# A change to a kernel

A Trainium2 kernel in Tile for eight cores. Each change is traced through the code before it is run; then its result is given, and at the end why.

## The inputs

From the reference program:

~~~python
D_MODEL = 1024
BATCH = 1
SEQ = 256
DEPTH = 1
D_MIX = D_MODEL
D_CONV = D_MIX // 2
D_ATTN = D_MIX - D_CONV
CONV_WIDTH = 3
ATTN_HEADS = 8
HEAD_DIM = D_ATTN // ATTN_HEADS
MOBA_BLOCK = 256
MOBA_TOPK = 3
Q_CHUNK = 128
D_PROJ = 3 * D_CONV + 3 * D_ATTN
PEER_HEADS = 8
PEER_NKEYS = 128
PEER_N = PEER_NKEYS * PEER_NKEYS
PEER_DKEY = 256
PEER_TOPK = 16
PEER_CHUNK = 128
EPS = 1e-6
NEG = -1e30
kernel_name = "hymba_conv_moba_peer_block"
_drawn_inputs = setup_float32
def setup_float32(seed: int = 0) -> dict:
    key = jax.random.key(0)
    ks = jax.random.split(key, 16)
    f32 = jnp.float32
    nrm = lambda k, shape, sc: jax.random.normal(k, shape, f32) * sc
    gain = lambda k, n: 1.0 + 0.02 * jax.random.normal(k, (DEPTH, n), f32)
    return {
        "x": jax.random.normal(ks[0], (BATCH, SEQ, D_MODEL), f32),
        "norm_mix_g": gain(ks[1], D_MODEL),
        "w_in": nrm(ks[2], (DEPTH, D_MODEL, D_PROJ), D_MODEL ** -0.5),
        "conv_w": nrm(ks[3], (DEPTH, CONV_WIDTH, D_CONV), CONV_WIDTH ** -0.5),
        "norm_conv_out_g": gain(ks[4], D_CONV),
        "norm_attn_out_g": gain(ks[5], D_ATTN),
        "w_out": nrm(ks[6], (DEPTH, D_MIX, D_MODEL), D_MIX ** -0.5),
        "norm_ffn_g": gain(ks[7], D_MODEL),
        "peer_w_query": nrm(ks[8], (DEPTH, D_MODEL, PEER_HEADS * PEER_DKEY), D_MODEL ** -0.5),
        "peer_sub_keys1": nrm(ks[9], (DEPTH, PEER_HEADS, PEER_NKEYS, PEER_DKEY // 2), (PEER_DKEY // 2) ** -0.5),
        "peer_sub_keys2": nrm(ks[10], (DEPTH, PEER_HEADS, PEER_NKEYS, PEER_DKEY // 2), (PEER_DKEY // 2) ** -0.5),
        "peer_down": nrm(ks[11], (DEPTH, PEER_N, D_MODEL), D_MODEL ** -0.5),
        "peer_up": nrm(ks[12], (DEPTH, PEER_N, D_MODEL), 0.5),
        "final_norm_g": 1.0 + 0.02 * jax.random.normal(ks[13], (D_MODEL,), f32),
    }
def setup_float32(seed=0):
    import zlib
    import numpy as np
    out = dict(_drawn_inputs(seed))
    spreads = {}
    factors = {}
    for name, (base, spread) in spreads.items():
        noise = np.random.default_rng([zlib.crc32(name.encode()), seed]).standard_normal(out[name].shape)
        drawn = base * np.exp(spread * noise) if base else spread * noise
        out[name] = __import__('jax').numpy.asarray(drawn.astype(out[name].dtype))
    for name, factor in factors.items():
        out[name] = (out[name] * factor).astype(out[name].dtype)
    return out
def setup_inputs():
    return {k: jnp.asarray(v).astype(jnp.bfloat16) for k, v in setup_float32(0).items()}
~~~

## The kernel

This version passes the check below. Lines that stand in the diff are not repeated here, as marked.

~~~python
import numpy as np
from concourse import mybir, bass
G8 = [list(range(8))]
A = mybir.AluOpType
AF = mybir.ActivationFunctionType
BF = mybir.dt.bfloat16
F32 = mybir.dt.float32
U32 = mybir.dt.uint32
I32 = mybir.dt.int32
X = mybir.AxisListType.X
EPS = 1e-6
NEG = -1e30
def input_shard_spec():
# ... lines 14 to 19 stand in the diff
        "peer_sub_keys2": (None, c, None, None),
        "peer_down": (None, c, None),
        "peer_up": (None, c, None),
    }
def kernel(tc, ins, outs):
    nc = tc.nc
    V, S, P, T = nc.vector, nc.scalar, nc.gpsimd, nc.tensor
    out = outs[0]
    with tc.sbuf_pool(name="sb", bufs=1) as pool, tc.psum_pool(name="ps", bufs=2) as pp:
        def sb(name, shape, dt=BF, tag=None):
            return pool.tile(list(shape), dt, name=name, tag=tag or name)
        def psD(name="psd", dt=F32, n=512):
            return pp.tile([128, n], dt, name=name, tag="D")
        def psS(name="pss", dt=F32, n=512):
            return pp.tile([128, n], dt, name=name, tag="S")
        def psG(name="psg", dt=F32, n=512):
# ... lines 36 to 50 stand in the diff
        for s, base in enumerate([1536, 2048, 2560, 512, 1024, 0]):
            nc.sync.dma_start(
                out=w[:, :, s, :],
                in_=wi[:, bass.ds(pid * 64 + base, 64)].rearrange("(a p) f -> p a f", p=128),
# ... lines 55 to 85 stand in the diff
        V.tensor_scalar(identf[:], dmat[:], 128.0, None, A.is_equal)
        ident = sb("ident", [128, 128])
        V.tensor_copy(ident[:], identf[:])
        d16 = sb("d16", [128, 128], I32)
        V.tensor_scalar(d16[:], dmat[:], 15, None, A.bitwise_and)
        m16 = sb("m16", [128, 128], F32)
        V.tensor_scalar(m16[:], d16[:], 0.0, None, A.is_equal)
        cmask = sb("cmask", [128, 128])
        V.tensor_scalar(cmask[:], dmat[:], 128.0, NEG, A.is_gt, A.mult)
        onesf = sb("onesf", [128, 128], F32)
# ... lines 96 to 113 stand in the diff
        P.iota(iorep[:], pattern=[[1, 128], [0, 16]], base=0, channel_multiplier=0, allow_small_or_imprecise_dtypes=True)
# ... lines 115 to 163 stand in the diff
            S.activation(rstd[:], lnx[:], AF.Exp, scale=-0.5)
            diag = sb("diag", [128, 2, 128], F32)
            rps = psS("rps")
            for tt in range(2):
                V.tensor_scalar(diag[:, tt, :], identf[:], rstd[:, tt : tt + 1], None, A.mult)
# ... lines 169 to 217 stand in the diff
            for k in range(8):
                T.matmul(bps[0:64, 0:256], w[:, k, 5, :], xT[:, k, :], start=(k == 0), stop=(k == 7))
            hS = sb("hS", [64, 256], F32)
            u = sb("u", [64, 258], F32)
            V.memset(u[:, 0:2], 0.0)
            cS = sb("cS", [64, 256], F32)
            bS = sb("bS", [64, 256], F32)
# ... lines 225 to 290 stand in the diff
            ktp = psS("ktp", BF, 1024)
            kyT = sb("kyT", [128, 2, 128])
# ... lines 293 to 304 stand in the diff
            vt = sb("vt", [128, 2, 2, 16], F32)
# ... lines 306 to 312 stand in the diff
                A.bitwise_and, A.bitwise_or,
            )
            for tt in range(2):
                for hf in range(2):
                    i = tt * 2 + hf
                    V.max(vt[:, tt, hf, 0:8], sE[:, i, :])
            for tt in range(2):
                for hf in range(2):
                    i = tt * 2 + hf
                    V.match_replace(tmp[:, i, :], vt[:, tt, hf, 0:8], sE[:, i, :], -3.0e38)
            for tt in range(2):
# ... lines 324 to 333 stand in the diff
            NC = 76
            cand = sb("cand", [128, 2, NC], F32)
            code = sb("code", [128, 2, NC], U32)
            vd4 = vd[:].rearrange("p (a b) k -> p a b k", a=2)
            off = 0
            for k0, k1, n2 in ((0, 1, 16), (1, 4, 8), (4, 16, 3)):
                n1 = k1 - k0
                sh = [128, 2, n1, n2]
                for dst, src, op in ((cand, vd4, A.add), (code, cd[:], A.bitwise_or)):
                    V.tensor_tensor(
                        dst[:, :, off : off + n1 * n2].rearrange("p a (b c) -> p a b c", b=n1),
                        src[:, :, 0, k0:k1].unsqueeze(3).broadcast_to(sh),
                        src[:, :, 1, 0:n2].unsqueeze(2).broadcast_to(sh),
                        op,
                    )
                off += n1 * n2
            cm = sb("cm", [128, 2, NC], F32)
            V.scalar_tensor_tensor(cm[:].bitcast(U32), cand[:].bitcast(U32), 0xFFFFC000, code[:], A.bitwise_and, A.bitwise_or)
            cm2 = sb("cm2", [128, 2, NC], F32)
            tv = sb("tv", [128, 2, 16], F32)
            for tt in range(2):
                V.max(tv[:, tt, 0:8], cm[:, tt, :])
            for tt in range(2):
                V.match_replace(cm2[:, tt, :], tv[:, tt, 0:8], cm[:, tt, :], -3.0e38)
            for tt in range(2):
                V.max(tv[:, tt, 8:16], cm2[:, tt, :])
            pk = sb("pk", [128, 16, 2, 3])
            tb = sb("tb", [128, 2, 16], F32)
            V.tensor_scalar(tb[:].bitcast(U32), tv[:].bitcast(U32), 0xFFFFC000, 0x2000, A.bitwise_and, A.bitwise_or)
            dd = sb("dd", [128, 2, 16], F32)
            V.tensor_tensor(dd[:], tb[:], tb[:, :, 0:1].broadcast_to([128, 2, 16]), A.subtract)
            th = sb("th", [128, 2, 16], F32)
            S.activation(th[:], dd[:], AF.Tanh, scale=0.5)
            ci = sb("ci", [128, 2, 2, 16], U32)
            V.tensor_scalar(ci[:, :, 0, :], tv[:].bitcast(U32), 7, 0x7F, A.logical_shift_right, A.bitwise_and)
            V.tensor_scalar(ci[:, :, 1, :], tv[:].bitcast(U32), 0x7F, None, A.bitwise_and)
            V.tensor_copy(pk[:, :, :, 0:2].rearrange("p k a q -> p a q k"), ci[:])
            den = sb("den", [128, 2, 16], F32)
            V.tensor_scalar(den[:], th[:], -1.0, 1.0, A.mult, A.add)
            rden = sb("rden", [128, 2, 16], F32)
            V.reciprocal(rden[:], den[:])
            ee = sb("ee", [128, 2, 16], F32)
            V.scalar_tensor_tensor(ee[:], th[:], 1.0, rden[:], A.add, A.mult)
            zz = sb("zz", [128, 2], F32)
# ... lines 378 to 401 stand in the diff
                for q in range(3):
                    lhs = ev3[:].rearrange("p r (k z) -> p (r k) z", z=6)[:, :, tt * 3 + q]
                    T.matmul(slp[:, q * 16 : q * 16 + 16], lhs, selc[:], start=True, stop=True)
                hk = sb(f"hk{tt}", [128, 3, 16])
                V.tensor_copy(hk[:].rearrange("p a b -> p (a b)"), slp[:, 0:48])
                eq1 = sb(f"eq1{tt}", [128, 128, 16], tag="eq1")
                av = sb(f"av{tt}", [128, 128, 16], tag=("t1", "av1")[tt])
                bv = sb(f"bv{tt}", [128, 128, 16], tag=("t0", "t2")[tt])
                bc = lambda q: hk[:, q, :].unsqueeze(1).broadcast_to([128, 128, 16])
                V.tensor_tensor(bv[:], iorep[:], bc(1), A.is_equal)
                V.tensor_tensor(eq1[:], iorep[:], bc(0), A.is_equal)
                V.tensor_tensor(av[:], eq1[:], bc(2), A.mult)
                gs = sb(f"gs{tt}", [128, 128, 16], tag=("t3", "gs1")[tt])
                for j4 in range(4):
                    gp = psG("gp")
                    for j in range(4):
                        jj = 4 * j4 + j
                        T.matmul(gp[:, j * 128 : j * 128 + 128], bv[:, :, jj], av[:, :, jj], start=True, stop=True)
                    dst = gs[:, :, 4 * j4 : 4 * j4 + 4].rearrange("p i j -> p j i")
                    src = gp[:].rearrange("p (j i) -> p j i", j=4)
                    if j4 % 2:
                        V.tensor_copy(dst, src)
# ... lines 424 to 454 stand in the diff
                fr = psS("fr")
                T.matmul(fr[:, 0:1], m16[:], fsq[:], start=True, stop=True)
                fl = sb(f"fl{tt}", [128, 1], F32)
                frs = sb(f"frs{tt}", [128, 1], F32)
                S.activation(fl[:], fr[:, 0:1], AF.Ln, bias=eps[:], scale=1.0 / 1024)
                S.activation(frs[:], fl[:], AF.Exp, scale=-0.5)
                fo.append(sb(f"fo{tt}", [128, 128]))
                V.scalar_tensor_tensor(fo[tt][:], fp[:, 0:128], frs[:, 0:1], gfin[:], A.mult, A.mult)
                send(evf[tt][:], fo[tt][:], repeat="R (b p) f -> S (R p) (b f)", sizes={"p": 16, "b": 8})
                nc.sync.dma_start(out=out[0, tt * 128 : tt * 128 + 128, :], in_=evf[tt][:])
~~~

## The check

Each version is built for the chip and then run in the instruction-level simulator with its race detector on. The run must end, and the outputs must be finite and agree with the reference within bounds. A version can fail by a data race, a semaphore race, a deadlock, NaN or inf, wrong values, a read of memory that it has not written, or a refusal by the build. The simulator fills memory that was never written with NaN and refuses most reads of bytes that still belong to an earlier tile. Tile gives a tile its slot at its first write; tiles of one tag take their slots in the order in which the code first writes them, while other ready work may be reordered; a deadlock over slots is found when the kernel is built.

## Change 1, to the kernel above

~~~diff
--- before.py
+++ after.py
@@ -14,6 +14,9 @@
     c = ("core_a", "core_b", "hbm")
     return {
         "conv_w": (None, None, c),
+        "norm_ffn_g": (None, c),
+        "norm_attn_out_g": (None, c),
+        "norm_conv_out_g": (None, c),
         "w_out": (None, None, c),
         "peer_w_query": (None, None, c),
         "peer_sub_keys1": (None, c, None, None),
@@ -36,15 +39,19 @@
             return pp.tile([128, n], dt, name=name, tag="G")
         def psO(name="pso", dt=F32, n=512):
             return pp.tile([128, n], dt, name=name, tag="O")
+        SY, DA = mybir.DependencyClass.Sync, mybir.DependencyReason.DATA
+        def gate(later, first):
+            tc.add_manual_dep(later.ins, first.ins.name, mybir.DependencyInfo(SY, DA), reason="pace the weight loads")
         xs = sb("xs", [128, 2, 1024], tag="t0")
         x = ins["x"][0]
-        nc.sync.dma_start(out=xs[:, 0, :], in_=x[0:128, :])
-        nc.scalar.dma_start(out=xs[:, 1, :], in_=x[128:256, :])
-        grow = sb("grow", [24, 128])
-        nc.scalar.dma_start(out=grow[0:8, :], in_=ins["norm_mix_g"][0].rearrange("(a b) -> a b", a=8))
-        nc.scalar.dma_start(out=grow[8:16, :], in_=ins["norm_ffn_g"][0].rearrange("(a b) -> a b", a=8))
-        nc.scalar.dma_start(out=grow[16:24, 0:64], in_=ins["norm_attn_out_g"][0].rearrange("(a b) -> a b", a=8))
-        nc.scalar.dma_start(out=grow[16:24, 64:128], in_=ins["norm_conv_out_g"][0].rearrange("(a b) -> a b", a=8))
+        for h in range(2):
+            for tt in range(2):
+                (nc.sync, nc.scalar)[tt].dma_start(
+                    out=xs[:, tt, h * 512 : h * 512 + 512], in_=x[tt * 128 : tt * 128 + 128, h * 512 : h * 512 + 512]
+                )
+        grow = sb("grow", [8, 128])
+        nc.scalar.dma_start(out=grow[:], in_=ins["norm_mix_g"][0].rearrange("(a b) -> a b", a=8))
+        S.preload_act_table_set("natural_log_exp_and_others")
         pid = nc.sync.partition_id()
         wi = ins["w_in"][0]
         w = sb("w", [128, 8, 6, 64], tag="t3")
@@ -55,31 +62,42 @@
             )
         cw = sb("cw", [64, 3])
         nc.sync.dma_start(out=cw[:], in_=ins["conv_w"][0].rearrange("k c -> c k"))
-        wo = sb("wo", [128, 8, 128])
-        wod = ins["w_out"][0]
-        nc.sync.dma_start(out=wo[0:64], in_=wod[512:1024, :].rearrange("(a p) f -> p a f", p=64))
-        nc.sync.dma_start(out=wo[64:128], in_=wod[0:512, :].rearrange("(a p) f -> p a f", p=64))
+        gsm = sb("gsm", [128, 3])
+        nc.sync.dma_start(out=gsm[:, 0:1], in_=ins["norm_ffn_g"][0].unsqueeze(1))
+        nc.sync.dma_start(out=gsm[0:64, 1:2], in_=ins["norm_attn_out_g"][0].unsqueeze(1))
+        nc.sync.dma_start(out=gsm[0:64, 2:3], in_=ins["norm_conv_out_g"][0].unsqueeze(1))
         xsl = sb("xsl", [128, 2, 128])
         nc.sync.dma_start(out=xsl[:], in_=x[:, bass.ds(pid * 128, 128)].rearrange("(a p) f -> p a f", p=128))
+        wo = sb("wo", [64, 2, 8, 128], tag="gs1")
+        wod = ins["w_out"][0]
+        nc.sync.dma_start(out=wo[:, 1], in_=wod[0:512, :].rearrange("(a p) f -> p a f", p=64))
+        nc.sync.dma_start(out=wo[:, 0], in_=wod[512:1024, :].rearrange("(a p) f -> p a f", p=64))
         keys = sb("keys", [128, 2, 128])
         nc.sync.dma_start(out=keys[:, 0, :], in_=ins["peer_sub_keys1"][0, 0])
         nc.sync.dma_start(out=keys[:, 1, :], in_=ins["peer_sub_keys2"][0, 0])
         dn = [sb(f"dn{i}", [128, 2, 1024]) for i in range(8)]
         dnd = ins["peer_down"][0].rearrange("(a p) f -> p a f", p=128)
-        for i in range(8):
-            nc.sync.dma_start(out=dn[i][:], in_=dnd[:, 2 * i : 2 * i + 2, :])
-        wq = sb("wq", [128, 8, 256])
-        nc.sync.dma_start(out=wq[:], in_=ins["peer_w_query"][0].rearrange("(a p) f -> p a f", p=128))
+        wq = sb("wq", [128, 8, 256], tag="t2")
         up = sb("up", [128, 16, 1024])
         upd = ins["peer_up"][0].rearrange("(a p) f -> p a f", p=128)
-        for i in range(8):
-            nc.sync.dma_start(out=up[:, 2 * i : 2 * i + 2, :], in_=upd[:, 2 * i : 2 * i + 2, :])
+        def load_dn(i):
+            return nc.sync.dma_start(out=dn[i][:], in_=dnd[:, 2 * i : 2 * i + 2, :])
+        def load_up(i):
+            return nc.sync.dma_start(out=up[:, 2 * i : 2 * i + 2, :], in_=upd[:, 2 * i : 2 * i + 2, :])
+        load_dn(0)
+        nc.sync.dma_start(out=wq[:], in_=ins["peer_w_query"][0].rearrange("(a p) f -> p a f", p=128))
+        g1 = [load_dn(1), load_dn(2)]
+        g2 = [load_dn(i) for i in (3, 4, 5, 6, 7)] + [load_up(i) for i in (0, 1, 2)]
         gfin = sb("gfin", [128, 128])
+        gfd = ins["final_norm_g"].rearrange("(b f) -> b f", b=8)
         for b in range(8):
-            nc.sync.dma_start(
-                out=gfin[16 * b : 16 * b + 16, :],
-                in_=ins["final_norm_g"][128 * b : 128 * b + 128].unsqueeze(0).broadcast_to([16, 128]),
-            )
+            g2.append(nc.sync.dma_start(out=gfin[16 * b : 16 * b + 16], in_=gfd[b : b + 1].broadcast_to([16, 128])))
+        g3 = [load_up(i) for i in (3, 4, 5, 6, 7)]
+        wz = sb("wz", [128, 256])
+        V.memset(wz[:], 0.0)
+        for i in range(14):
+            wps = psO("wps")
+            T.matmul(wps[:, 0:256], wz[:, 0:128], wz[:], start=True, stop=True)
         dmat = sb("dmat", [128, 128], I32)
         P.iota(dmat[:], pattern=[[1, 128]], base=128, channel_multiplier=-1)
         identf = sb("identf", [128, 128], F32)
@@ -96,18 +114,8 @@
         V.memset(onesf[:], 1.0)
         eps = sb("eps", [128, 1], F32)
         V.memset(eps[:], EPS)
-        blk = sb("blk", [128, 2])
-        V.memset(blk[:], 0.0)
-        V.memset(blk[0:64, 0:1], 1.0)
-        V.memset(blk[64:128, 1:2], 1.0)
         onec = sb("onec", [128, 1])
         V.memset(onec[:], 1.0)
-        blki = sb("blki", [16, 128], I32)
-        P.iota(blki[:], pattern=[[1, 2], [0, 64]], base=0, channel_multiplier=1)
-        blkj = sb("blkj", [16, 128], I32)
-        V.tensor_scalar(blkj[:], blki[:], 1, None, A.bitwise_and)
-        blk16 = sb("blk16", [16, 128], F32)
-        V.tensor_scalar(blk16[:], blkj[:], 0.0, None, A.is_equal)
         iow = sb("iow", [128, 4, 128], I32)
         P.iota(iow[:], pattern=[[0, 4], [1, 128]], base=0, channel_multiplier=0)
         iorep = sb("iorep", [128, 128, 16])
@@ -115,49 +123,54 @@
         voff = sb("voff", [128, 2, 2], F32)
         V.memset(voff[:], 0.0)
         V.memset(voff[:, :, 0:1], 0.25)
-        xpad = [sb(f"xpad{i}", [128, 1152]) for i in range(2)]
-        for i in range(2):
-            P.memset(xpad[i][:], 0.0)
+        idpad = sb("idpad", [128, 1024])
+        P.memset(idpad[:], 0.0)
         pidv = nc.vector.partition_id()
         selc = sb("selc", [128, 16])
         V.tensor_copy(selc[:], ident[:, bass.ds(pidv * 16, 16)])
-        every1 = sb("every1", [128, 8, 256])
-        rows1 = sb("rows1", [16, 256], F32)
+        V.tensor_copy(idpad[:, bass.ds(pidv * 128, 128)], ident[:])
+        evC = sb("evC", [64, 8, 256])
+        evA = sb("evA", [64, 8, 256])
+        rowsC = sb("rowsC", [8, 256], F32)
+        rowsA = sb("rowsA", [8, 256], F32)
         xg = sb("xg", [128, 8, 256])
         rows2 = sb("rows2", [8, 256], F32)
-        xown = sb("xown", [128, 8, 2, 16])
         ev3 = sb("ev3", [128, 8, 96])
         ge = [sb(f"ge{i}", [128, 8, 256]) for i in range(2)]
-        red = [sb(f"red{i}", [128, 8, 128]) for i in range(2)]
+        red = [[sb(f"red{i}{n}", [128, 8, 64]) for n in range(2)] for i in range(2)]
         evf = [sb(f"evf{i}", [128, 1024]) for i in range(2)]
-        bufs = [every1, rows1, xg, rows2, xown, ev3, *ge, *red, *evf]
-        with tc.collective(replica_groups=G8, shared_outs=[b[:] for b in bufs], sems=12) as cc:
+        bufs = [evC, evA, rowsC, rowsA, xg, rows2, ev3, *ge, *red[0], *red[1], *evf]
+        with tc.collective(replica_groups=G8, shared_outs=[b[:] for b in bufs], sems=len(bufs)) as cc:
             sems = list(cc.sems)
             def send(dst, src, **kw):
                 s = sems.pop(0)
                 inc = cc.remote_dma_broadcast_einops(dst, src, remote_sem=s, **kw)
                 cc.wait_inc(s, inc, acquire=[dst])
             gps = psS("gps", BF, 1024)
-            T.transpose(gps[:, 0:24], grow[:], ident[0:24, 0:24])
-            gT = sb("gT", [128, 24], F32)
-            V.tensor_copy(gT[:], gps[:, 0:24])
+            T.transpose(gps[:, 0:8], grow[:], ident[0:8, 0:8])
+            gT = sb("gT", [128, 8], F32)
+            V.tensor_copy(gT[:], gps[:, 0:8])
+            gf = sb("gf", [128, 3], F32)
+            V.tensor_copy(gf[:], gsm[:])
             xT = sb("xT", [128, 8, 256], tag="t1")
             for h in range(2):
-                pt = psD("xtp", BF, 1024)
-                pv = pt[:].rearrange("p (k t) -> p k t", k=4)
-                for tt in range(2):
-                    for k in range(4):
-                        kk = 4 * h + k
-                        T.transpose(pv[:, k, tt * 128 : tt * 128 + 128], xs[:, tt, kk * 128 : kk * 128 + 128], ident[:])
-                if h == 0:
-                    V.tensor_tensor(xT[:, 0:4, :], pv, gT[:, 0:4].unsqueeze(2).broadcast_to([128, 4, 256]), A.mult)
-                else:
-                    for k in range(4):
-                        S.activation(xT[:, 4 + k, :], pv[:, k, :], AF.Copy, scale=gT[:, 4 + k : 5 + k])
+                for c in range(2):
+                    pt = (psD if c == 0 else psG)("xtp", BF, 1024)
+                    pv = pt[:, 0:512].rearrange("p (k t) -> p k t", k=2)
+                    kk = 4 * h + 2 * c
+                    for tt in range(2):
+                        for k in range(2):
+                            T.transpose(pv[:, k, tt * 128 : tt * 128 + 128], xs[:, tt, (kk + k) * 128 : (kk + k) * 128 + 128], ident[:])
+                    if c == 0:
+                        V.tensor_tensor(xT[:, kk : kk + 2, :], pv, gT[:, kk : kk + 2].unsqueeze(2).broadcast_to([128, 2, 256]), A.mult)
+                    else:
+                        for k in range(2):
+                            S.activation(xT[:, kk + k, :], pv[:, k, :], AF.Copy, scale=gT[:, kk + k : kk + k + 1])
             ssq = sb("ssq", [128, 2], F32)
-            junk = sb("junk", [128, 1024])
-            for tt in range(2):
-                S.activation(junk[:], xs[:, tt, :], AF.Square, accum_out=ssq[:, tt : tt + 1])
+            junk = sb("junk", [128, 1024], tag="ob1")
+            junk2 = sb("junk2", [128, 1024], tag="ob0")
+            S.activation(junk[:], xs[:, 0, :], AF.Square, accum_out=ssq[:, 0:1])
+            V.tensor_tensor_reduce(junk2[:], xs[:, 1, :], xs[:, 1, :], 1.0, 0.0, A.mult, A.add, ssq[:, 1:2])
             lnx = sb("lnx", [128, 2], F32)
             rstd = sb("rstd", [128, 2], F32)
             S.activation(lnx[:], ssq[:], AF.Ln, bias=eps[:], scale=1.0 / 1024)
@@ -169,49 +182,55 @@
                 T.matmul(rps[:, tt * 128 : tt * 128 + 128], onesf[:], diag[:, tt, :], start=True, stop=True)
             rx = sb("rx", [128, 256], F32)
             V.tensor_copy(rx[:], rps[:, 0:256])
+            rs8 = sb("rs8", [128, 2], F32)
+            V.tensor_scalar(rs8[:], rstd[:], 0.125, None, A.mult)
             qk = psG("qk")
             for k in range(8):
                 T.matmul(qk[:, 0:256], w[:, k, 0:2, :], xT[:, k, :], start=(k == 0), stop=(k == 7))
             qT = sb("qT", [64, 256])
             kT = sb("kT", [64, 256])
-            V.tensor_tensor(qT[:], qk[0:64, 0:256], rx[0:64, :], A.mult)
+            S.activation(qT[:], qk[0:64, 0:256], AF.Copy)
             V.tensor_tensor(kT[:], qk[64:128, 0:256], rx[64:128, :], A.mult)
-            vps = psO("vps")
-            for tt in range(2):
-                for k in range(8):
-                    T.matmul(vps[:, tt * 64 : tt * 64 + 64], xT[:, k, tt * 128 : tt * 128 + 128], w[:, k, 2, :], start=(k == 0), stop=(k == 7))
-            vv = sb("vv", [128, 2, 64])
-            for tt in range(2):
-                S.activation(vv[:, tt, :], vps[:, tt * 64 : tt * 64 + 64], AF.Copy, scale=rstd[:, tt : tt + 1])
-            mT = sb("mT", [128, 256])
+            mA = sb("mA", [64, 256])
             rmax = sb("rmax", [128, 2], F32)
             nb = sb("nb", [128, 2], F32)
             rsum = sb("rsum", [128, 2], F32)
             rinv = sb("rinv", [128, 2], F32)
             pr = sb("pr", [128, 2, 256])
             pn = sb("pn", [128, 2, 256])
-            sps = psG("sps")
-            for qt in range(2):
+            spt = [psG("sps0"), psO("sps1")]
+            for qt in (1, 0):
                 n = 128 * (qt + 1)
-                sv = sps[:, qt * 256 : qt * 256 + n]
+                sv = spt[qt][:, 0:n]
                 T.matmul(sv, qT[:, qt * 128 : qt * 128 + 128], kT[:, 0:n], start=True, stop=False)
-                T.matmul(sps[:, qt * 256 + n - 128 : qt * 256 + n], ident[:], cmask[:], start=False, stop=True)
+                T.matmul(spt[qt][:, n - 128 : n], ident[:], cmask[:], start=False, stop=True)
                 V.reduce_max(rmax[:, qt : qt + 1], sv, axis=X)
-                V.tensor_scalar(nb[:, qt : qt + 1], rmax[:, qt : qt + 1], -0.125, None, A.mult)
-                S.activation(pr[:, qt, 0:n], sv, AF.Exp, bias=nb[:, qt : qt + 1], scale=0.125, accum_out=rsum[:, qt : qt + 1])
+                V.scalar_tensor_tensor(nb[:, qt : qt + 1], rmax[:, qt : qt + 1], -1.0, rs8[:, qt : qt + 1], A.mult, A.mult)
+                S.activation(pr[:, qt, 0:n], sv, AF.Exp, bias=nb[:, qt : qt + 1], scale=rs8[:, qt : qt + 1], accum_out=rsum[:, qt : qt + 1])
                 V.reciprocal(rinv[:, qt : qt + 1], rsum[:, qt : qt + 1])
                 V.tensor_scalar(pn[:, qt, 0:n], pr[:, qt, 0:n], rinv[:, qt : qt + 1], None, A.mult)
+            vps = psS("vps")
+            for tt in range(2):
+                for k in range(8):
+                    T.matmul(vps[:, tt * 64 : tt * 64 + 64], xT[:, k, tt * 128 : tt * 128 + 128], w[:, k, 2, :], start=(k == 0), stop=(k == 7))
+            vv = sb("vv", [128, 2, 64])
+            for tt in range(2):
+                S.activation(vv[:, tt, :], vps[:, tt * 64 : tt * 64 + 64], AF.Copy, scale=rstd[:, tt : tt + 1])
             ptp = psO("ptp", BF, 1024)
-            T.transpose(ptp[:, 0:128], pn[:, 0, 0:128], ident[:])
+            pT = sb("pT", [128, 384])
             T.transpose(ptp[:, 128:256], pn[:, 1, 0:128], ident[:])
             T.transpose(ptp[:, 256:384], pn[:, 1, 128:256], ident[:])
-            pT = sb("pT", [128, 384])
+            T.transpose(ptp[:, 0:128], pn[:, 0, 0:128], ident[:])
             V.tensor_copy(pT[:], ptp[:, 0:384])
             ops = psG("ops")
             T.matmul(ops[0:64, 0:256], vv[:, 0, :], pT[:, 0:256], start=True, stop=False)
             T.matmul(ops[0:64, 128:256], vv[:, 1, :], pT[:, 256:384], start=False, stop=True)
-            S.activation(mT[0:64, :], ops[0:64, 0:256], AF.Copy)
-            chp = psO("chp")
+            mAi = V.tensor_scalar(mA[:], ops[0:64, 0:256], gf[0:64, 1:2], None, A.mult)
+            sqA = sb("sqA", [64, 256])
+            S.activation(sqA[:], ops[0:64, 0:256], AF.Square)
+            for d in g1:
+                gate(d, mAi)
+            chp = psD("chp")
             for k in range(8):
                 T.matmul(chp[:, 0:256], w[:, k, 3:5, :], xT[:, k, :], start=(k == 0), stop=(k == 7))
             bps = psS("bps")
@@ -225,66 +244,77 @@
             V.tensor_tensor(hS[:], chp[64:128, 0:256], rx[64:128, :], A.mult)
             V.tensor_tensor(cS[:], chp[0:64, 0:256], rx[0:64, :], A.mult)
             V.tensor_tensor(bS[:], bps[0:64, 0:256], rx[0:64, :], A.mult)
-            P.tensor_tensor(u[:, 2:258], cS[:], hS[:], A.mult)
+            V.tensor_tensor(u[:, 2:258], cS[:], hS[:], A.mult)
             cwf = sb("cwf", [64, 3], F32)
             V.tensor_copy(cwf[:], cw[:])
             y0 = sb("y0", [64, 256], F32)
             V.tensor_scalar(y0[:], u[:, 0:256], cwf[:, 0:1], None, A.mult)
-            y1 = sb("y1", [64, 256], F32)
-            V.scalar_tensor_tensor(y1[:], u[:, 1:257], cwf[:, 1:2], y0[:], A.mult, A.add)
-            y2 = sb("y2", [64, 256], F32)
-            V.scalar_tensor_tensor(y2[:], u[:, 2:258], cwf[:, 2:3], y1[:], A.mult, A.add)
-            V.tensor_tensor(mT[64:128, :], y2[:], bS[:], A.mult)
-            send(every1[:], mT[:], repeat="R p f -> S p R f")
-            msq = sb("msq", [128, 256])
-            V.tensor_tensor(msq[:], mT[:], mT[:], A.mult)
-            r1p = psS("r1p")
-            T.matmul(r1p[0:2, 0:256], blk[:], msq[:], start=True, stop=True)
-            r1 = sb("r1", [2, 256], F32)
-            V.tensor_copy(r1[:], r1p[0:2, 0:256])
-            send(rows1[:], r1[:], repeat="R p f -> S (R p) f")
-            wog = sb("wog", [128, 8, 128])
-            V.tensor_tensor(wog[:], wo[:], gT[:, 16:24].unsqueeze(2).broadcast_to([128, 8, 128]), A.mult)
-            s1p = psS("s1p")
-            T.matmul(s1p[:, 0:256], blk16[:], rows1[:], start=True, stop=True)
-            ln1 = sb("ln1", [128, 256], F32)
-            ry = sb("ry", [128, 256])
-            S.activation(ln1[:], s1p[:, 0:256], AF.Ln, bias=eps[:], scale=1.0 / 512)
-            S.activation(ry[:], ln1[:], AF.Exp, scale=-0.5)
-            mn = sb("mn", [128, 8, 256], tag="t2")
-            x1p = psG("x1p")
-            for tt in range(2):
-                T.matmul(x1p[:, tt * 128 : tt * 128 + 128], xsl[:, tt, :], ident[:], start=(tt == 0), stop=False)
-            for h in range(4):
-                V.tensor_tensor(mn[:, 2 * h : 2 * h + 2, :], every1[:, 2 * h : 2 * h + 2, :], ry[:].unsqueeze(1).broadcast_to([128, 2, 256]), A.mult)
-                for r in (2 * h, 2 * h + 1):
-                    T.matmul(x1p[:, 0:256], wog[:, r, :], mn[:, r, :], start=False, stop=(r == 7))
-            fg = sb("fg", [128, 1], F32)
+            V.scalar_tensor_tensor(y0[:], u[:, 1:257], cwf[:, 1:2], y0[:], A.mult, A.add)
+            V.scalar_tensor_tensor(y0[:], u[:, 2:258], cwf[:, 2:3], y0[:], A.mult, A.add)
+            V.tensor_tensor(y0[:], y0[:], bS[:], A.mult)
+            mC = sb("mC", [64, 256])
+            S.activation(mC[:], y0[:], AF.Copy, scale=gf[0:64, 2:3])
+            sqC = sb("sqC", [64, 256])
+            S.activation(sqC[:], y0[:], AF.Square)
+            def row(name, sq, n):
+                rp = psS(name + "p")
+                T.matmul(rp[0:1, 0:256], onec[0:n, :], sq[:], start=True, stop=True)
+                rr = sb(name, [1, 256], F32)
+                V.tensor_copy(rr[:], rp[0:1, 0:256])
+                return rr
+            def rms_bcast(name, rows, count):
+                sp = psS(name + "p")
+                T.matmul(sp[:, 0:256], onesf[0:8, :], rows[:], start=True, stop=True)
+                ln = sb(name + "l", [128, 256], F32, tag="lnr")
+                r = sb(name, [128, 256], F32)
+                S.activation(ln[:], sp[:, 0:256], AF.Ln, bias=eps[:], scale=1.0 / count)
+                S.activation(r[:], ln[:], AF.Exp, scale=-0.5)
+                return r
+            send(evC[:], mC[:], repeat="R p f -> S p R f")
+            send(rowsC[:], row("rwC", sqC, 64)[:], repeat="R p f -> S (R p) f")
+            send(evA[:], mA[:], repeat="R p f -> S p R f")
+            send(rowsA[:], row("rwA", sqA, 64)[:], repeat="R p f -> S (R p) f")
+            xlp = psO("xlp")
+            for tt in range(2):
+                T.matmul(xlp[:, tt * 128 : tt * 128 + 128], xsl[:, tt, :], ident[:], start=True, stop=True)
+            xl = sb("xl", [128, 256], F32)
+            S.activation(xl[:], xlp[:, 0:256], AF.Copy)
+            rC = rms_bcast("rC", rowsC, 512)
+            pC = psG("pC")
+            for r in range(8):
+                T.matmul(pC[:, 0:256], wo[:, 1, r, :], evC[:, r, :], start=(r == 0), stop=(r == 7))
+            tC = sb("tC", [128, 256], F32)
+            tX = tC
+            tG = sb("tG", [128, 256], F32)
+            V.tensor_tensor(tC[:], pC[:, 0:256], rC[:], A.mult)
+            V.tensor_tensor(tX[:], tC[:], xl[:], A.add)
+            V.tensor_scalar(tG[:], tX[:], gf[:, 0:1], None, A.mult)
+            rA = rms_bcast("rA", rowsA, 512)
+            pA = psG("pA")
+            for r in range(8):
+                T.matmul(pA[:, 0:256], wo[:, 0, r, :], evA[:, r, :], start=(r == 0), stop=(r == 7))
+            tA = sb("tA", [128, 256], F32)
+            V.tensor_tensor(tA[:], pA[:, 0:256], rA[:], A.mult)
+            x1g = sb("x1g", [128, 256])
+            x1gi = V.scalar_tensor_tensor(x1g[:], tA[:], gf[:, 0:1], tG[:], A.mult, A.add)
+            for d in g2:
+                gate(d, x1gi)
+            send(xg[:], x1g[:], repeat="R p f -> S p R f")
+            x1 = sb("x1", [128, 256], F32)
+            V.tensor_tensor(x1[:], tA[:], tX[:], A.add)
+            sq2 = sb("sq2", [128, 256])
+            S.activation(sq2[:], x1[:], AF.Square)
+            send(rows2[:], row("rw2", sq2, 128)[:], repeat="R p f -> S (R p) f")
             x1s = sb("x1s", [128, 256])
-            x1g = sb("x1g", [128, 256])
-            sq2 = sb("sq2", [128, 256])
-            fgr = sb("fgr", [128, 1], F32)
-            V.tensor_copy(fgr[:], gT[:, bass.ds(pidv + 8, 1)])
-            V.tensor_scalar(x1g[:], x1p[:, 0:256], fgr[:, 0:1], None, A.mult)
-            S.activation(sq2[:], x1p[:, 0:256], AF.Square)
-            send(xg[:], x1g[:], repeat="R p f -> S p R f")
-            r2p = psS("r2p")
-            T.matmul(r2p[0:1, 0:256], onec[:], sq2[:], start=True, stop=True)
-            r2 = sb("r2", [1, 256], F32)
-            V.tensor_copy(r2[:], r2p[0:1, 0:256])
-            send(rows2[:], r2[:], repeat="R p f -> S (R p) f")
-            S.activation(x1s[:], x1p[:, 0:256], AF.Copy)
-            send(
-                xown[:].rearrange("p r a j -> p (r a) j"),
-                x1s[:].rearrange("p (a s j) -> p a s j", a=2, s=8),
-                rearrange="R p a S j -> S p (R a) j",
-            )
-            s2p = psS("s2p")
-            T.matmul(s2p[:, 0:256], onesf[0:8, :], rows2[:], start=True, stop=True)
-            ln2 = sb("ln2", [128, 256], F32)
-            rf = sb("rf", [128, 256])
-            S.activation(ln2[:], s2p[:, 0:256], AF.Ln, bias=eps[:], scale=1.0 / 1024)
-            S.activation(rf[:], ln2[:], AF.Exp, scale=-0.5)
+            S.activation(x1s[:], x1[:], AF.Copy)
+            rf = rms_bcast("rf", rows2, 1024)
+            rcp = psS("rcp")
+            for tt in range(2):
+                T.matmul(rcp[:, tt : tt + 1], rows2[:, tt * 128 : tt * 128 + 128], onesf[0:8, 0:1], start=True, stop=True)
+            rcl = sb("rcl", [128, 2], F32)
+            rfc = sb("rfc", [128, 2], F32)
+            S.activation(rcl[:], rcp[:, 0:2], AF.Ln, bias=eps[:], scale=1.0 / 1024)
+            S.activation(rfc[:], rcl[:], AF.Exp, scale=-0.5)
             h2 = sb("h2", [128, 8, 256])
             for h in range(4):
                 V.tensor_tensor(h2[:, 2 * h : 2 * h + 2, :], xg[:, 2 * h : 2 * h + 2, :], rf[:].unsqueeze(1).broadcast_to([128, 2, 256]), A.mult)
@@ -293,12 +323,14 @@
             for hf in range(2):
                 T.transpose(ktp[:, hf * 128 : hf * 128 + 128], keys[:, hf, :], ident[:])
             V.tensor_copy(kyT[:].rearrange("p a b -> p (a b)"), ktp[:, 0:256])
-            qp = psS("qp")
             qr = sb("qr", [128, 2, 256])
+            ql = sb("ql", [128, 2, 256])
             for hf in range(2):
+                qp = psG("qp")
                 for k in range(8):
-                    T.matmul(qp[:, hf * 256 : hf * 256 + 256], wq[:, k, hf * 128 : hf * 128 + 128], h2[:, k, :], start=(k == 0), stop=(k == 7))
-                V.tensor_copy(qr[:, hf, :], qp[:, hf * 256 : hf * 256 + 256])
+                    T.matmul(qp[:, 0:256], wq[:, k, hf * 128 : hf * 128 + 128], xg[:, k, :], start=(k == 0), stop=(k == 7))
+                S.activation(qr[:, hf, :], qp[:, 0:256], AF.Copy)
+                V.tensor_tensor(ql[:, hf, :], qp[:, 0:256], qr[:, hf, :], A.subtract)
             scp = psS("scp")
             sE = sb("sE", [128, 4, 128], F32)
             tmp = sb("tmp", [128, 4, 128], F32)
@@ -306,7 +338,8 @@
             for tt in range(2):
                 for hf in range(2):
                     i = tt * 2 + hf
-                    T.matmul(scp[:, i * 128 : i * 128 + 128], qr[:, hf, tt * 128 : tt * 128 + 128], kyT[:, hf, :], start=True, stop=True)
+                    T.matmul(scp[:, i * 128 : i * 128 + 128], qr[:, hf, tt * 128 : tt * 128 + 128], kyT[:, hf, :], start=True, stop=False)
+                    T.matmul(scp[:, i * 128 : i * 128 + 128], ql[:, hf, tt * 128 : tt * 128 + 128], kyT[:, hf, :], start=False, stop=True)
             V.scalar_tensor_tensor(
                 sE[:].rearrange("p a b -> p (a b)").bitcast(U32),
                 scp[:].bitcast(U32), 0xFFFFFF80, iow[:].rearrange("p a b -> p (a b)").bitcast(U32),
@@ -324,10 +357,13 @@
                 for hf in range(2):
                     i = tt * 2 + hf
                     V.max(vt[:, tt, hf, 8:16], tmp[:, i, :])
+            vs = sb("vs", [128, 2, 2, 16], F32)
+            for tt in range(2):
+                V.tensor_scalar(vs[:, tt], vt[:, tt], rfc[:, tt : tt + 1], None, A.mult)
             vmo = sb("vmo", [128, 2, 2], F32)
-            V.tensor_tensor(vmo[:], vt[:, :, :, 0], voff[:], A.add)
+            V.tensor_tensor(vmo[:], vs[:, :, :, 0], voff[:], A.add)
             vd = sb("vd", [128, 4, 16], F32)
-            V.tensor_tensor(vd[:], vt[:].rearrange("p a b k -> p (a b) k"), vmo[:].rearrange("p a b -> p (a b)").unsqueeze(2).broadcast_to([128, 4, 16]), A.subtract)
+            V.tensor_tensor(vd[:], vs[:].rearrange("p a b k -> p (a b) k"), vmo[:].rearrange("p a b -> p (a b)").unsqueeze(2).broadcast_to([128, 4, 16]), A.subtract)
             cd = sb("cd", [128, 2, 2, 16], U32)
             V.tensor_scalar(cd[:, :, 0, :], vt[:, :, 0, :].bitcast(U32), 0x7F, 7, A.bitwise_and, A.logical_shift_left)
             V.tensor_scalar(cd[:, :, 1, :], vt[:, :, 1, :].bitcast(U32), 0x7F, None, A.bitwise_and)
@@ -378,24 +414,10 @@
             V.reduce_sum(zz[:], ee[:], axis=X)
             rz = sb("rz", [128, 2], F32)
             V.reciprocal(rz[:], zz[:])
-            V.tensor_tensor(pk[:, :, :, 2].rearrange("p k a -> p a k"), ee[:], rz[:].unsqueeze(2).broadcast_to([128, 2, 16]), A.mult)
+            pki = V.tensor_tensor(pk[:, :, :, 2].rearrange("p k a -> p a k"), ee[:], rz[:].unsqueeze(2).broadcast_to([128, 2, 16]), A.mult)
+            for d in g3:
+                gate(d, pki)
             send(ev3[:], pk[:].rearrange("p k a q -> p (k a q)"), repeat="R p f -> S p R f")
-            for e in range(16):
-                tp = psD("tp", BF, 1024)
-                for k in range(8):
-                    T.transpose(tp[:, k * 128 : k * 128 + 128], dn[e // 2][:, e % 2, k * 128 : k * 128 + 128], ident[:])
-                dst = dn[e // 2][:, e % 2, :]
-                if e % 2:
-                    S.activation(dst, tp[:], AF.Copy)
-                else:
-                    V.tensor_copy(dst, tp[:])
-            gel = sb("gel", [128, 16, 256])
-            for e2 in range(8):
-                dp = psD("dp")
-                for e in range(2):
-                    for k in range(8):
-                        T.matmul(dp[:, e * 256 : e * 256 + 256], dn[e2][:, e, k * 128 : k * 128 + 128], h2[:, k, :], start=(k == 0), stop=(k == 7))
-                S.activation(gel[:, 2 * e2 : 2 * e2 + 2, :].rearrange("p a b -> p (a b)"), dp[:], AF.Gelu)
             hT = [sb(f"hT{i}", [128, 16, 128]) for i in range(2)]
             for tt in range(2):
                 slp = psS("slp")
@@ -424,31 +446,46 @@
                     else:
                         S.activation(dst, src, AF.Copy)
                 send(ge[tt][:], gs[:].rearrange("p (s a) j -> p s (a j)", s=8), rearrange="R p S f -> S p R f")
+            for e in range(16):
+                tp = psD("tp", BF, 1024)
+                for k in range(8):
+                    T.transpose(tp[:, k * 128 : k * 128 + 128], dn[e // 2][:, e % 2, k * 128 : k * 128 + 128], ident[:])
+                dst = dn[e // 2][:, e % 2, :]
+                if e % 2:
+                    S.activation(dst, tp[:], AF.Copy)
+                else:
+                    V.tensor_copy(dst, tp[:])
+            gel = sb("gel", [128, 16, 256])
+            for e2 in range(8):
+                dp = psD("dp")
+                for e in range(2):
+                    for k in range(8):
+                        T.matmul(dp[:, e * 256 : e * 256 + 256], dn[e2][:, e, k * 128 : k * 128 + 128], h2[:, k, :], start=(k == 0), stop=(k == 7))
+                S.activation(gel[:, 2 * e2 : 2 * e2 + 2, :].rearrange("p a b -> p (a b)"), dp[:], AF.Gelu)
+            S.preload_act_table_set("natural_log_exp_and_others")
             fo = []
             for tt in range(2):
-                V.tensor_tensor(
-                    hT[tt][:].rearrange("p a (r j) -> p a r j", r=8),
-                    gel[:, :, tt * 128 : tt * 128 + 128].rearrange("p a (r j) -> p a r j", r=8),
-                    ge[tt][:].rearrange("p r (a j) -> p a r j", a=16),
-                    A.mult,
-                )
-                po = [psO(f"po{tt}{n}") for n in range(2)]
-                for e in range(16):
-                    for n in range(2):
-                        T.matmul(po[n][:], hT[tt][:, e, :], up[:, e, n * 512 : n * 512 + 512], start=(e == 0), stop=(e == 15))
+                po = [(psO, psD)[tt](f"po{tt}{n}") for n in range(2)]
+                for q in range(4):
+                    V.tensor_tensor(
+                        hT[tt][:, 4 * q : 4 * q + 4, :].rearrange("p a (r j) -> p a r j", r=8),
+                        gel[:, 4 * q : 4 * q + 4, tt * 128 : tt * 128 + 128].rearrange("p a (r j) -> p a r j", r=8),
+                        ge[tt][:].rearrange("p r (a j) -> p a r j", a=16)[:, 4 * q : 4 * q + 4],
+                        A.mult,
+                    )
+                fp = psS("fp")
+                fv = fp[:, 0:128].rearrange("p (n f) -> p n f", n=2)
                 ob = sb(f"ob{tt}", [128, 1024])
-                V.tensor_copy(ob[:, 0:512], po[0][:])
-                S.activation(ob[:, 512:1024], po[1][:], AF.Copy)
-                send(red[tt][:], ob[:], rearrange="R (S p) (b f) -> S (b p) R f", sizes={"p": 16, "b": 8})
-                P.tensor_copy(
-                    xpad[tt][:].rearrange("p (b q) -> p b q", q=144)[:, :, 0:16],
-                    xown[:, :, tt, :],
-                )
-                fp = psS("fp")
-                for b in range(8):
-                    T.matmul(fp[:, 0:128], xpad[tt][:, b * 128 : b * 128 + 128], ident[:], start=(b == 0), stop=False)
-                for r in range(8):
-                    T.matmul(fp[:, 0:128], ident[:], red[tt][:, r, :], start=False, stop=(r == 7))
+                for n in range(2):
+                    T.matmul(po[n][:], x1s[:, tt * 128 : tt * 128 + 128], idpad[:].rearrange("p (b n f) -> p n b f", b=8, n=2)[:, n], start=True, stop=False)
+                    for e in range(16):
+                        T.matmul(po[n][:], hT[tt][:, e, :], up[:, e, :].rearrange("p (b n f) -> p n b f", b=8, n=2)[:, n], start=False, stop=(e == 15))
+                    V.tensor_copy(ob[:, n * 512 : n * 512 + 256], po[n][:, 0:256])
+                    S.activation(ob[:, n * 512 + 256 : n * 512 + 512], po[n][:, 256:512], AF.Copy)
+                    send(red[tt][n][:], ob[:, n * 512 : n * 512 + 512], rearrange="R (S p) (b f) -> S (b p) R f", sizes={"p": 16, "b": 8})
+                for n in range(2):
+                    for r in range(8):
+                        T.matmul(fv[:, n, :], ident[:], red[tt][n][:, r, :], start=(r == 0), stop=(r == 7))
                 fsq = sb(f"fsq{tt}", [128, 1], F32)
                 fj = sb(f"fj{tt}", [128, 128])
                 S.activation(fj[:], fp[:, 0:128], AF.Square, accum_out=fsq[:])
~~~

### Trace

1. The diff, hunk by hunk.
- Shard spec: three gains become per-core shards, 1024/8 = 128 and 512/8 = 64 values.
- Loads: `xs` in four pieces, `grow` shrinks to [8,128], new `gsm` [128,3], `wo` [64,2,8,128] on tag `gs1`, `wq` on tag `t2`, gated weight loads g1, g2, g3, 14 warm-up matmuls on O.
- Constants: `blk`, `blk16`, `xpad` go; `idpad` comes.
- Collective: 15 buffers, `sems=len(bufs)`.
- Front: `gf` is copied from `gsm`, `xT` uses D and G, `junk2` comes from a Vector reduce, tags `ob1` and `ob0`.
- Attention: q is unscaled, `rs8` holds the scale, tiles are `sps0` on G and `sps1` on O.
- Convolution, `mC`, `mA`, split sends, `tC`, `tA`, `x1g`, `x1`.
- Query: `qr` plus residue `ql`; `vs` scales by `rfc`.
- The down projection moves later; output halves are sent separately, with po1 on D.

2. Semaphores. The list is evC, evA, rowsC, rowsA, xg, rows2, ev3 = 7, plus 2 ge, 4 red, 2 evf = 15. Sends: four for C and A, xg, rows2, ev3 = 7; ge twice = 9; red 2 × 2 = 13; evf twice = 15. Each `sems.pop(0)` gets its own semaphore and `wait_inc` names its buffer. The count closes.

3. Gates: can they close a cycle? `gate(d, mAi)` holds dn1 and dn2. `mAi` reads `ops` and `gf`, which need x, w and gsm, all loaded before dn1 in code order. g2 (dn3..7, up0..2, gfin) waits for `x1gi`, which needs wo, xsl and the C and A sends. g3 waits for `pki`, which needs keys and wq, both ahead of g1. No gating instruction reads a gated buffer. The only later sync transfers printed are the output stores, after everything. No cycle appears.

4. Shared tags. `wo` is 2·8·128·2 = 4096 B and precedes gs1 (128·16·2 = 4096 B); its last reader is the pA loop, long before tt = 1 writes gs1. `wq` on t2 has its last reader in the query loop, ahead of `bv1`. `junk` and `junk2` are 2048 B each, finished before ob1 and ob0. `lnr` is written by Ln and read by Exp before the next call writes it. Tile orders each reuse by releases, and no later tile must be written before the earlier one ends.

5. PSUM. Four tags with two slots are 8 banks. The warm-up `wps` tiles have no reader and release after the matmul. tt = 0 takes both O slots, tt = 1 both D slots after the dp tiles. `xlp` has start=True for columns 0:128 and 128:256. The second start clears bits, not data (the Trainium skill, PSUM), and neither group continues, so the data stay.

6. Attention scaling. For qt = 1, n = 256: raw q times normalised k, plus the mask on columns 128:256; for qt = 0, n = 128. The maximum times `-1.0` times `rs8` gives the bias, and `rs8` is the scale, so exp(rs8·(s − max)) equals the old form. A masked entry becomes exp of about −1e29, which is 0. Only `pn[:,0,0:128]` is read for qt = 0, which is written.

7. Mixing algebra. `wo[:,1]` holds rows 0:512 (conv), `wo[:,0]` rows 512:1024 (attention), and each core's slice r is 64 rows, matching evC and evA at [64,8,256]. tC = pC·rC + xl, x1 = tA + tC, and x1g = tA·g + tC·g. The aliasing `tX = tC` is in place with the same access pattern. rms uses 512 over eight rows, right for 8 × 64 features. These close.

8. Query and top-k. `xg` is not multiplied by rf, a positive factor per token, so the rank is unchanged; `rfc` restores it in `vs`. `qr` + `ql` recovers the product. Codes still come from the low bits of `vt`. This closes.

9. Output. For n = 0, `up[:, e, :]` viewed as (b n f) gives 8 × 64 = 512 columns, the same view as idpad. Core pid's x1s is added only at block pid, so after the sum over r each column has its residual once. Red is [(b p), R, 64], and fv[:, n] takes 64 columns. For tt = 1, n = 1, the tokens are 128:256 and the last receiver fills columns 64:128 of fp. All 128 are written before the Square.

10. New reads against writers. `idpad` is memset whole, then a block is copied. `grow` 8 rows are loaded and `gps[:, 0:8]` is read. `wz` is memset. Now `gsm = sb("gsm", [128, 3])`. Its writers are `gsm[:, 0:1]` with 128 rows, `gsm[0:64, 1:2]`, and `gsm[0:64, 2:3]`. Are columns 1 and 2 of partitions 64 to 127 ever written? No other printed line names gsm before `V.tensor_copy(gf[:], gsm[:])`.

11. That copy reads all 128 × 3 elements. Written: 128 + 64 + 64 = 256 of 384; 128 elements are not. The tag is gsm's own in a pool with bufs=1, so no earlier tile filled them, and no memset touches them. The later uses are `gf[0:64, 1:2]`, `gf[0:64, 2:3]` and `gf[:, 0:1]`, so the fill would not reach an output. The read of unwritten bytes itself still happens, on every core and every schedule, near the start. The old `grow` had rows 16:24 filled in both halves of its columns, so its transpose read nothing unwritten.

12. Weighing. Gates, tags, semaphores and algebra close. The one finding is the full-tile copy from `gsm`, which is certain and early. The forecast is that the simulator reports a read of memory never written; a report as NaN on the way is the nearest alternative, and a pass is left only if a harmless copy of unwritten bytes is tolerated.

Verdict before the run: it reads memory that it has not written, or goes out of bounds (chance of passing: 14 in 100).

### Result

The version read memory that it had not written, or went out of bounds.

~~~text
concourse.bass_interp.WorkerFailure: Worker process crashed during simulation: 1 (exit code 1), 2 (exit code 1), 3 (exit code 1), 4 (exit code 1), 5 (exit code 1), 6 (exit code 1), 7 (exit code 1), 8 (exit code 1)
Worker 1 raised RuntimeError: Attempt to read data for sbuf tensor gsm_119 (id: 10) accessed memory that's partially uninitialized
(The other workers' errors are in this exception's `raised`, and on stderr.)
~~~

## Trying a fix

Steps 10 and 11 found this fault. The message's `gsm_119` is the tile `gsm`, [128, 3]; "partially uninitialized" matches the 128 of its 384 elements, columns 1 and 2 of partitions 64 to 127, that `V.tensor_copy(gf[:], gsm[:])` reads unwritten. The repair copies only loaded ranges.

~~~diff
--- before.py
+++ after.py
@@ -152,5 +152,6 @@
             V.tensor_copy(gT[:], gps[:, 0:8])
             gf = sb("gf", [128, 3], F32)
-            V.tensor_copy(gf[:], gsm[:])
+            V.tensor_copy(gf[:, 0:1], gsm[:, 0:1])
+            V.tensor_copy(gf[0:64, 1:3], gsm[0:64, 1:3])
             xT = sb("xT", [128, 8, 256], tag="t1")
             for h in range(2):
~~~

The two copies read 128 and 128 elements, all loaded by the three transfers, and the later readers take only `gf[:, 0:1]`, `gf[0:64, 1:2]` and `gf[0:64, 2:3]`. No space or semaphore is added. The first run stopped early, so a second fault may show in the sends, the gates, the reused tags or the values of the top-k; that is the main risk left. Chance of passing: 72 in 100.

The patched version passed the check.

The run confirms that the split copy removes the unwritten read, and that no second fault of the kind the forecast feared shows in the simulator; the patched version was not run on a chip. It cures the fault without changing any value that reaches an output. It costs one more Vector copy. A memset of `gsm` ahead of its loads was another place to mend, untried here.

## Why change 1 failed

The rule stated under "The check" decides the case: a version can fail by a read of memory that it has not written, and for a plain `V.tensor_copy` such as this one it does so whether or not the values are used. Before the change, the loads of `grow` filled each row range across all its columns.

By the code, a chip would copy leftover bytes into `gf` on partitions 64 to 127, columns 1 and 2, which nothing uses, so only the checker objects; not run on a chip.

The trace in hindsight. The forecast was right, and steps 10 and 11 decided it: they set the three loads against the full copy. Step 11 also saw that the unwritten elements reach no output, and step 12 still weighed the read itself as the fault.

Step 4's slot order and step 3's gates rest on printed code. The patched version leaves both unchanged and passes, which bears them out for the simulator.

To carry over. When separate loads of different partition heights are packed as columns of one tile, compare the union of the written rectangles with the range of every read, a whole-tile read such as `gsm[:]` above all, even where later code uses only the written part.
